# A change to a kernel

A Trainium2 kernel in raw Bass. Each change is traced through the code before it is run; then its result is given, and at the end why.

## The inputs

From the reference program:

~~~python
D_MODEL = 1024
BATCH = 1
SEQ = 2048
DEPTH = 2
CHUNK = 64
D_MIX = D_MODEL
N_GROUPS = 4
GROUP_W = D_MIX // N_GROUPS
HEAD_DIM = 64
N_HEADS_G = GROUP_W // HEAD_DIM
FOX_BLOCK = 128
SWA_WINDOW = 128
SWA_CHUNKS = SWA_WINDOW // CHUNK
SWA_KV_HEADS = 2
KV_W = SWA_KV_HEADS * HEAD_DIM
RWKV_LORA = 64
RWKV_PRE = 3 * GROUP_W + 2 * RWKV_LORA
CONV_WIDTH = 3
ROPE_THETA = 10000.0
EPS = 1e-6
RWKV_LN_EPS = 64e-5
IN_COLS = (GROUP_W, GROUP_W, GROUP_W, N_HEADS_G, GROUP_W,
           RWKV_PRE, GROUP_W,
           GROUP_W, KV_W, KV_W, GROUP_W,
           GROUP_W, GROUP_W, GROUP_W, GROUP_W)
D_IN = 3 * GROUP_W + N_HEADS_G + GROUP_W + RWKV_PRE + GROUP_W + GROUP_W + 2 * KV_W + GROUP_W + 4 * GROUP_W
kernel_name = "hybrid_fox_rwkv7_swa_shortconv_trunk"
_drawn_inputs = setup_inputs
def setup_inputs(seed: int = 0) -> dict:
    key = jax.random.key(seed)
    ks = jax.random.split(key, 24)
    f32 = jnp.float32
    L = DEPTH
    def nrm(k, shape, scale):
        return jax.random.normal(k, shape, f32) * scale
    return {
        "x": nrm(ks[0], (BATCH, SEQ, D_MODEL), 1.0),
        "norm_g": 1.0 + nrm(ks[1], (L, D_MODEL), 0.02),
        "w_in": nrm(ks[2], (L, D_MODEL, D_IN), D_MODEL ** -0.5),
        "fox_b_f": 2.0 + nrm(ks[3], (L, N_HEADS_G), 0.5),
        "fox_q_norm": 1.0 + nrm(ks[4], (L, HEAD_DIM), 0.02),
        "fox_k_norm": 1.0 + nrm(ks[5], (L, HEAD_DIM), 0.02),
        "rwkv_mu": jax.random.uniform(ks[6], (L, RWKV_PRE), f32),
        "rwkv_w0": -3.0 + nrm(ks[7], (L, GROUP_W), 0.5),
        "rwkv_w_up": nrm(ks[8], (L, RWKV_LORA, GROUP_W), 0.1 * RWKV_LORA ** -0.5),
        "rwkv_a0": nrm(ks[9], (L, GROUP_W), 0.1),
        "rwkv_a_up": nrm(ks[10], (L, RWKV_LORA, GROUP_W), 0.5 * RWKV_LORA ** -0.5),
        "rwkv_k_k": 0.85 + nrm(ks[11], (L, GROUP_W), 0.05),
        "rwkv_k_a": 1.0 + nrm(ks[12], (L, GROUP_W), 0.05),
        "rwkv_r_k": nrm(ks[13], (L, N_HEADS_G, HEAD_DIM), 0.1),
        "rwkv_ln_g": 1.0 + nrm(ks[14], (L, GROUP_W), 0.02),
        "rwkv_ln_b": nrm(ks[15], (L, GROUP_W), 0.02),
        "swa_sinks": nrm(ks[16], (L, N_HEADS_G), 0.5),
        "swa_q_norm": 1.0 + nrm(ks[17], (L, HEAD_DIM), 0.02),
        "swa_k_norm": 1.0 + nrm(ks[18], (L, HEAD_DIM), 0.02),
        "conv_w": nrm(ks[19], (L, CONV_WIDTH, GROUP_W), CONV_WIDTH ** -0.5),
        "w_out": nrm(ks[20], (L, D_MIX, D_MODEL), D_MIX ** -0.5),
    }
def setup_inputs(seed=0):
    import zlib
    import numpy as np
    out = dict(_drawn_inputs(seed))
    spreads = {}
    factors = {'fox_q_norm': 8.0,
     'fox_k_norm': 8.0,
     'rwkv_w_up': 8.0,
     'rwkv_a0': 3.029,
     'rwkv_k_k': 4.39,
     'rwkv_ln_g': 7.222,
     'rwkv_ln_b': 6.724,
     'swa_sinks': 8.0,
     'swa_q_norm': 8.0,
     'swa_k_norm': 8.0}
    for name, (base, spread) in spreads.items():
        noise = np.random.default_rng([zlib.crc32(name.encode()), seed]).standard_normal(out[name].shape)
        drawn = base * np.exp(spread * noise) if base else spread * noise
        out[name] = __import__('jax').numpy.asarray(drawn.astype(out[name].dtype))
    for name, factor in factors.items():
        out[name] = (out[name] * factor).astype(out[name].dtype)
    return out
~~~

## The kernel

This version passes the check below. Parts that the changes do not touch are left out, as marked.

~~~python
import concourse.bass as bass
from concourse import mybir
from contextlib import ExitStack
import numpy as np
F32 = mybir.dt.float32
F32R = mybir.dt.float32r
BF16 = mybir.dt.bfloat16
ALU = mybir.AluOpType
ACT = mybir.ActivationFunctionType
AX = mybir.AxisListType
L, T, DM = 2, 2048, 1024
GW, HD, NH = 256, 64, 4
DIN = 3972
KC = DM // 128
TB = 512
NB = T // TB
NT = T // 128
PAD = 64
CH = 64
R_FQ, R_FK, R_FV, R_FF, R_FG = 0, 256, 512, 768, 772
R_PRE, R_RG, R_SQ, R_SK, R_SV, R_SG = 1028, 1924, 2180, 2436, 2564, 2692
# ... lines 22 to 26 left out
def take(eng, sem, n):
    eng.wait_ge(sem, n)
    eng.sem_inc(sem, -n)
class Phase:
# ... lines 31 to 37 left out
    def sb(self, n, shape, dt=F32):
        return self.ctx.enter_context(self.nc.sbuf_tensor(f"{self.name}_{n}", shape, dt))
    def ps(self, n, shape, dt=F32):
        return self.ctx.enter_context(self.nc.psum_tensor(f"{self.name}_{n}", shape, dt))
    def sem(self, n):
        self.sems.append(self.nc.alloc_semaphore(f"{self.name}_{n}"))
        return self.sems[-1]
# ... lines 45 to 47 left out
def phase_load_x(nc, x, xT, consts, projT):
    with ExitStack() as ctx:
        P = Phase(nc, ctx, "lx")
        ident = P.sb("ident", [128, 128])
        xin, xo = P.sb("xin", [128, DM]), P.sb("xo", [128, KC, 128])
        zero = P.sb("zero", [128, PAD])
        pt = P.ps("pt", [128, KC, 128])
        c_in, x_in, t_done, o_rdy, st, z_rdy, z_st = (P.sem(n) for n in ("c_in", "x_in", "t_done", "o_rdy", "st", "z_rdy", "z_st"))
# ... lines 56 to 83 left out
def phase_store_x(nc, xT, out, consts):
    with ExitStack() as ctx:
        P = Phase(nc, ctx, "sx")
        ident = P.sb("ident", [128, 128])
        xin, xo = P.sb("xin", [128, KC, 128]), P.sb("xo", [128, DM])
        pt = P.ps("pt", [128, KC, 128])
        c_in, x_in, t_done, o_rdy, st = (P.sem(n) for n in ("c_in", "x_in", "t_done", "o_rdy", "st"))
# ... lines 91 to 112 left out
def phase_project(nc, l, xT, w_in, par, consts, projT):
    with ExitStack() as ctx:
        P = Phase(nc, ctx, "pj")
# ... lines 116 to 127 left out
        c_in, c_rdy, sq_rdy, ss_rdy, ss_free, var_rdy, sd_rdy, h_rdy, hi_rdy, sq_free, h_all = (
            P.sem(n) for n in ("c_in", "c_rdy", "sq_rdy", "ss_rdy", "ss_free", "var_rdy", "sd_rdy", "h_rdy", "hi_rdy", "sq_free", "h_all"))
# ... lines 130 to 142 left out
        def pairs(eng, body):
# ... lines 144 to 147 left out
            last = R_FG + (DIN - R_FG) // 256 * 256
# ... lines 149 to 151 left out
        def _(sp):
# ... lines 153 to 158 left out
            def body(r0, r1, m1):
                for q, r, m in ((0, r0, 128), (1, r1, m1)):
                    take(sp, raw_free[q], 1)
                    sp.dma_start(raw[q][:, :, 0:m], wl[:, bass.ds(r, m)].rearrange("(k p) c -> p k c", p=128)).then_inc(raw_in[q], 16)
                for q, r, m in ((0, r0, 128), (1, r1, m1)):
                    for b in range(NB):
                        take(sp, stage_rdy[b % 2], 1)
                        sp.dma_start(projT[bass.ds(r, m), PAD + b * TB:PAD + (b + 1) * TB], stage[b % 2][0:m, :]).then_inc(stage_st[b % 2], 16)
# ... lines 167 to 170 left out
        def _(act):
# ... lines 172 to 180 left out
            def body(r0, r1, m1):
                for q, m in ((0, 128), (1, m1)):
                    take(act, raw_in[q], 16)
                    take(act, w_free[q], 1)
                    nc.scalar.activation(w_hi[q][:, :, 0:m], raw[q][:, :, 0:m], ACT.Copy).then_inc(whi_rdy[q], 1)
            pairs(act, body)
        @block.gpsimd
        def _(pool):
# ... lines 189 to 198 left out
            def body(r0, r1, m1):
                for q, m in ((0, 128), (1, m1)):
                    take(pool, whi_rdy[q], 1)
                    ins = nc.gpsimd.tensor_tensor(w_lo[q][:, :, 0:m], raw[q][:, :, 0:m], w_hi[q][:, :, 0:m].bitcast(F32), ALU.subtract)
                    ins.then_inc(w_rdy[q], 1)
                    pool.drain().then_inc(raw_free[q], 1)
            pairs(pool, body)
        @block.tensor
        def _(pe):
# ... lines 208 to 219 left out
            def body(r0, r1, m1):
                for q, m in ((0, 128), (1, m1)):
                    take(pe, w_rdy[q], 1)
                    for b in range(NB):
                        take(pe, acc_free[b % 2], 1)
                        for k in range(KC):
                            cols = slice(b * TB, (b + 1) * TB)
                            nc.tensor.matmul(acc[b % 2][0:m, :], w_hi[q][:, k, 0:m], h_hi[:, k, cols], start=(k == 0), stop=False)
                            nc.tensor.matmul(acc[b % 2][0:m, :], w_hi[q][:, k, 0:m], h_lo[:, k, cols], start=False, stop=False)
                            ins = nc.tensor.matmul(acc[b % 2][0:m, :], w_lo[q][:, k, 0:m], h_hi[:, k, cols], start=False, stop=(k == KC - 1))
                        ins.then_inc(acc_rdy[b % 2], 1)
                    pe.drain().then_inc(w_free[q], 1)
            pairs(pe, body)
        @block.vector
        def _(v):
            v.wait_ge(c_in, 32)
            v.sem_inc(ss_free, 1)
            v.sem_inc(acc_free[0], 1)
            v.sem_inc(acc_free[1], 1)
            with v.Fori(0, NB // 2) as i:
                for q in range(2):
                    take(v, ss_rdy, 1)
                    nc.vector.tensor_scalar(rst[:], ss[:], 1.0 / DM, EPS, ALU.mult, ALU.add).then_inc(var_rdy, 1)
                    take(v, sd_rdy, 1)
                    nc.vector.reciprocal(rst[:], rst[:]).then_inc(ss_free, 1)
# ... lines 245 to 249 left out
            def body(r0, r1, m1):
                for q, m in ((0, 128), (1, m1)):
                    for b in range(NB):
                        take(v, acc_rdy[b % 2], 1)
                        take(v, stage_st[b % 2], 16)
                        nc.vector.tensor_copy(stage[b % 2][0:m, :], acc[b % 2][0:m, :]).then_inc(stage_rdy[b % 2], 1)
                        v.drain().then_inc(acc_free[b % 2], 1)
            v.sem_inc(stage_st[0], 16)
            v.sem_inc(stage_st[1], 16)
            pairs(v, body)
def phase_rwkv_prep(nc, l, projT, par, lora, consts, rw, pend):
    with ExitStack() as ctx:
        P = Phase(nc, ctx, "rp")
# ... lines 263 to 270 left out
        pw, pa, pk, pb = (P.ps(n, [128, 2, TB]) for n in ("pw", "pa", "pk", "pb"))
        c_in, p_in, xs_rdy, th_rdy, lora_rdy, t_rdy, cum_rdy, exp_rdy, sqk_rdy, ssk_rdy, sdk_rdy, rk_rdy, bs_rdy, out_rdy, st, pre_free, pst = (
            P.sem(n) for n in ("c_in", "p_in", "xs_rdy", "th_rdy", "lora_rdy", "t_rdy", "cum_rdy", "exp_rdy", "sqk_rdy", "ssk_rdy", "sdk_rdy", "rk_rdy", "bs_rdy", "out_rdy", "st", "pre_free", "pst"))
        half_rdy = P.sem("half_rdy")
        block = ctx.enter_context(nc.Block())
        @block.sync
        def _(sp):
# ... lines 278 to 281 left out
            with sp.Fori(0, NB) as i:
                take(sp, pre_free, 1)
                sp.dma_start(pre[:], projT[R_PRE:R_PRE + 896, bass.ds(i * TB + (PAD - 1), TB + 1)].rearrange("(k p) t -> p k t", p=128)).then_inc(p_in, 16)
                take(sp, out_rdy, 1)
                for n, buf in enumerate((b["ta"], b["tr"], b["tb"], b["tk"], xs[:, 4:6, :], b["bv"])):
                    sp.dma_start(rw[n * GW:(n + 1) * GW, bass.ds(i * TB, TB)].rearrange("(k p) t -> p k t", p=128), buf[:, :, :]).then_inc(st, 16)
                sp.wait_ge(st, 96)
                sp.sem_inc(st, -96)
                sp.sem_inc(pre_free, 1)
# ... lines 291 to 293 left out
        def _(v):
            v.wait_ge(c_in, 64)
            nc.vector.tensor_scalar(half[:], pars[:], 0.5, None, ALU.mult).then_inc(half_rdy, 1)
            v.sem_inc(pre_free, 1)
            V = nc.vector
            r_, k_, v_ = xs[:, 0:2, :], xs[:, 2:4, :], xs[:, 4:6, :]
            with v.Fori(0, NB) as i:
# ... lines 301 to 319 left out
                V.tensor_tensor(b["cmp"][:], b["cum"][:], b["lw"][:], ALU.subtract).then_inc(cum_rdy, 1)
# ... lines 321 to 347 left out
        def _(act):
            act.wait_ge(half_rdy, 1)
            A = nc.scalar.activation
            with act.Fori(0, NB) as i:
                take(act, xs_rdy, 1)
                A(th[:], xs[0:64, 6, :], ACT.Tanh).then_inc(th_rdy, 1)
# ... lines 354 to 358 left out
                ins.then_inc(t_rdy, 1)
# ... lines 360 to 362 left out
                A(b["pq"][:], b["cmp"][:], ACT.Exp).then_inc(exp_rdy, 1)
                take(act, ssk_rdy, 1)
                A(b["nrm"][:], pk[:], ACT.Sqrt).then_inc(sdk_rdy, 1)
        @block.tensor
        def _(pe):
            pe.wait_ge(c_in, 64)
            M = nc.tensor.matmul
# ... lines 370 to 384 left out
def phase_rwkv_scan(nc, l, rw, pend, consts, masks, mixT):
    with ExitStack() as ctx:
        P = Phase(nc, ctx, "rs")
        ident = P.sb("ident", [128, 128])
# ... lines 389 to 401 left out
        S = P.sb("S", [64, 2, NH, 64])
        yst = P.sb("yst", [64, NH, 128])
        bk = P.ps("bk", [128, 8, 512])
        def bank(i, w=128):
# ... lines 406 to 408 left out
        sems = ("c_in", "i_in", "tok", "n_rdy", "mb", "mk", "tok_ev", "d_rdy", "x1_rdy", "ak_rdy", "p2_m", "p2t_m", "p2_a", "p2_d", "s3a", "s3d", "p4_a", "x2_d", "s4a", "s4d", "p8_a", "x3_d",
                "s5", "x4", "s6a", "s6d", "x4_a", "y_d", "s7", "x5", "s8a", "s8d", "x5_a", "y2_d", "s9", "x6", "q_m", "q_a", "wz_m", "wz_d", "g_m", "g_d", "s_m", "s_d", "s2_m", "s2_d", "y_m", "y_a", "y_st", "in_free", "i_ok", "p4t_d", "y_ev")
        s = {n: P.sem(n) for n in sems}
# ... lines 412 to 414 left out
        def _(sp):
            sp.dma_start(ident[:], consts[:, 0:128]).then_inc(s["c_in"], 16)
            sp.dma_start(mk[:], masks.rearrange("p (k t) -> p k t", t=128)[:, 0:6, :]).then_inc(s["c_in"], 16)
            sp.dma_start(pe_all[:], pend.rearrange("(h c) n -> c h n", c=64)).then_inc(s["c_in"], 16)
            with sp.Fori(0, NT) as t:
# ... lines 420 to 427 left out
                sp.dma_start(mixT[GW:2 * GW, cols].rearrange("(h c) t -> c h t", c=64), yst[:]).then_inc(s["y_st"], 16)
            sp.wait_ge(s["y_st"], 16)
        @block.tensor
        def _(pe):
            pe.wait_ge(s["c_in"], 48)
            pe.wait_ge(s["i_ok"], 1)
            M, Tr = nc.tensor.matmul, nc.tensor.transpose
# ... lines 435 to 538 left out
        def _(v):
# ... lines 540 to 545 left out
            v.sem_inc(s["in_free"], 1)
# ... lines 547 to 549 left out
            with v.Fori(0, NT) as t:
# ... lines 551 to 555 left out
                V.tensor_tensor(Dt[:], two34[:, :, 0, :], mask(3), ALU.mult).then_inc(s["d_rdy"], 1)
# ... lines 557 to 567 left out
                V.tensor_tensor(x1[:], two34[:, :, 1, :], px[:, :, 1, :], ALU.add).then_inc(s["x2_d"], 1)
# ... lines 569 to 586 left out
                v.sem_inc(s["in_free"], 1)
# ... lines 588 to 593 left out
        def _(act):
            act.wait_ge(s["i_ok"], 2)
            act.sem_inc(s["y_st"], 16)
            act.sem_inc(s["y_ev"], 1)
            C = nc.scalar.copy
            def tk(n, c=1):
                take(act, s[n], c)
            with act.Fori(0, NT) as t:
# ... lines 602 to 625 left out
def phase_head_norm(nc, l, projT, par, consts, rope, fa):
    with ExitStack() as ctx:
        P = Phase(nc, ctx, "hn")
        pars, gsc = P.sb("pars", [128, NPAR]), P.sb("gsc", [128, 7])
        bones, perm = P.sb("bones", [128, 128]), P.sb("perm", [128, 128])
        cs = P.sb("cs", [128, 2, T])
        x, sq, rs, sw = (P.sb(n, [128, T]) for n in ("x", "sq", "rs", "sw"))
        f, g, one, F4 = P.sb("f", [4, T]), P.sb("g", [4, T]), P.sb("one", [4, T]), P.sb("F4", [4, 4, T])
        ss, pr = P.ps("ss", [128, T]), P.ps("pr", [128, T])
        names = ("c_in", "f_in", "z_rdy", "e_rdy", "F_rdy", "F_st", "x_in", "sq_rdy", "ss_rdy", "v_rdy", "r_rdy", "y_rdy", "sw_rdy", "o_rdy", "st", "x_free")
        s = {n: P.sem(n) for n in names}
        block = ctx.enter_context(nc.Block())
        def tiles(eng, body):
            with eng.Fori(0, 4) as i:
                body(i * 128, i, False)
            with eng.Fori(0, 3) as i:
                body(i * 128 + R_SQ, i + 4, True)
        @block.sync
        def _(sp):
# ... lines 645 to 648 left out
            sp.dma_start(f[:], projT[R_FF:R_FF + 4, PAD:PAD + T]).then_inc(s["f_in"], 16)
            def body(row, j, rot):
                take(sp, s["x_free"], 1)
                sp.dma_start(x[:], projT[bass.ds(row, 128), PAD:PAD + T]).then_inc(s["x_in"], 16)
                take(sp, s["o_rdy"], 1)
                sp.dma_start(projT[bass.ds(row, 128), PAD:PAD + T], x[:]).then_inc(s["st"], 16)
                take(sp, s["st"], 16)
                sp.sem_inc(s["x_free"], 1)
            tiles(sp, body)
# ... lines 658 to 661 left out
        def _(act):
            A = nc.scalar.activation
            take(act, s["z_rdy"], 1)
            A(g[:], g[:], ACT.Exp, scale=-1.0)
            act.drain()
            A(g[:], g[:], ACT.Ln, bias=1.0).then_inc(s["e_rdy"], 1)
            def body(row, j, rot):
                take(act, s["x_in"], 16)
                A(sq[:], x[:], ACT.Square).then_inc(s["sq_rdy"], 1)
                take(act, s["v_rdy"], 1)
                A(rs[:], rs[:], ACT.Ln)
                act.drain()
                A(rs[:], rs[:], ACT.Exp, scale=-0.5).then_inc(s["r_rdy"], 1)
            tiles(act, body)
        @block.tensor
        def _(pe):
            pe.wait_ge(s["c_in"], 64)
            def body(row, j, rot):
                take(pe, s["sq_rdy"], 1)
                for c in range(NB):
                    ins = nc.tensor.matmul(ss[:, c * TB:(c + 1) * TB], bones[:], sq[:, c * TB:(c + 1) * TB], start=True, stop=True)
                ins.then_inc(s["ss_rdy"], 1)
                if rot:
                    take(pe, s["y_rdy"], 1)
                    for c in range(NB):
                        ins = nc.tensor.matmul(pr[:, c * TB:(c + 1) * TB], perm[:], x[:, c * TB:(c + 1) * TB], start=True, stop=True)
                    ins.then_inc(s["sw_rdy"], 1)
            tiles(pe, body)
        @block.vector
        def _(v):
            V = nc.vector
            v.wait_ge(s["c_in"], 64)
            v.sem_inc(s["x_free"], 1)
            V.tensor_copy(gsc[:], pars[:, C_GN:C_GN + 7])
            v.drain()
            for c in (0, 4):
                V.tensor_scalar(gsc[:, c:c + 2], gsc[:, c:c + 2], HD ** -0.5, None, ALU.mult)
            take(v, s["f_in"], 16)
            V.tensor_scalar(f[:], f[:], pars[0:4, C_BF:C_BF + 1], None, ALU.add)
# ... lines 701 to 705 left out
            V.scalar_tensor_tensor(f[:], f[:], 0.0, g[:], ALU.min, ALU.subtract)
            v.drain()
            V.tensor_tensor_scan(F4[:, 0, :], one[:], f[:], 0.0, ALU.mult, ALU.add)
            v.drain()
            V.tensor_scalar(F4[:, 3, :], F4[:, 0, :], -1.0, None, ALU.mult).then_inc(s["F_rdy"], 1)
            def body(row, j, rot):
                take(v, s["ss_rdy"], 1)
                V.tensor_scalar(rs[:], ss[:], 1.0 / HD, EPS, ALU.mult, ALU.add).then_inc(s["v_rdy"], 1)
                take(v, s["r_rdy"], 1)
                ins = V.scalar_tensor_tensor(x[:], x[:], gsc[:, bass.ds(j, 1)], rs[:], ALU.mult, ALU.mult)
                if not rot:
                    ins.then_inc(s["o_rdy"], 1)
                    return
                v.drain().then_inc(s["y_rdy"], 1)
                take(v, s["sw_rdy"], 1)
                V.tensor_tensor(sw[:], pr[:], cs[:, 1, :], ALU.mult)
                V.tensor_tensor(x[:], x[:], cs[:, 0, :], ALU.mult)
                v.drain()
                V.tensor_tensor(x[:], x[:], sw[:], ALU.add).then_inc(s["o_rdy"], 1)
            tiles(v, body)
def phase_fox(nc, l, projT, fa, consts, mixT):
    with ExitStack() as ctx:
        P = Phase(nc, ctx, "fx")
        ident, cm = P.sb("ident", [128, 128]), P.sb("cm", [128, 128])
# ... lines 730 to 747 stand in the diff
            sp.dma_start(cm[:], consts[:, 1024:1152]).then_inc(s["c_in"], 16)
            with sp.Fori(0, NH) as h:
                take(sp, s["in_free"], 1)
                tok = slice(PAD, PAD + T)
                sp.dma_start(vc[:], projT[bass.ds(h * HD + R_FV, HD), tok]).then_inc(s["in"], 16)
                sp.dma_start(qs[0:64, :], projT[bass.ds(h * HD, HD), tok]).then_inc(s["in"], 16)
                sp.dma_start(ks[0:64, :], projT[bass.ds(h * HD + R_FK, HD), tok]).then_inc(s["in"], 16)
                sp.dma_start(qs[64:66, :], fa[bass.ds(h * 4, 2), :]).then_inc(s["in"], 16)
                sp.dma_start(ks[64:66, :], fa[bass.ds(h * 4 + 2, 2), :]).then_inc(s["in"], 16)
# ... lines 757 to 807 stand in the diff
            V = nc.vector
            v.wait_ge(s["c_in"], 32)
            V.tensor_copy(identb[:], ident[:])
# ... lines 811 to 854 stand in the diff
    with ExitStack() as ctx:
        P = Phase(nc, ctx, "sw")
        KW = 192
# ... lines 858 to 968 stand in the diff
        pars, bones = P.sb("pars", [128, NPAR]), P.sb("bones", [128, 128])
        wo_hi, wo_lo = P.sb("wo_hi", [128, KC, DM], F32R), P.sb("wo_lo", [128, KC, DM], F32R)
        raw = P.sb("raw", [128, DM])
        y, g, th = (P.sb(n, [128, KC, TB]) for n in ("y", "g", "th"))
        cv = P.sb("cv", [128, 3, 2, TB + 2])
        bv, sq = P.sb("bv", [128, 2, TB]), P.sb("sq", [128, 2, TB])
        m_hi, m_lo = P.sb("m_hi", [128, KC, TB], F32R), P.sb("m_lo", [128, KC, TB], F32R)
        stage = [P.sb(f"stage{q}", [128, TB]) for q in range(2)]
        pm, pv = P.ps("pm", [128, 2, TB]), P.ps("pv", [128, 2, TB])
        acc = [P.ps(f"acc{q}", [128, TB]) for q in range(2)]
        names = ("c_in", "raw_in", "raw_free", "rhi", "w_all", "y_in", "y_free", "g_in", "cv_in", "th_rdy", "u_rdy", "pm_rdy", "sq_rdy", "pv_rdy", "v_rdy", "r_rdy", "mix_rdy", "hi_rdy", "lo_rdy", "m_free", "x_st", "x_free", "x_in", "st_all", "y_in2")
        s = {n: P.sem(n) for n in names}
        acc_rdy = [P.sem(f"acc_rdy{q}") for q in range(2)]
        acc_free = [P.sem(f"acc_free{q}") for q in range(2)]
        stage_in = [P.sem(f"stage_in{q}") for q in range(2)]
        stage_rdy = [P.sem(f"stage_rdy{q}") for q in range(2)]
        stage_st = [P.sem(f"stage_st{q}") for q in range(2)]
        block = ctx.enter_context(nc.Block())
        wl = lay(w_out, l)
        @block.sync
        def _(sp):
            sp.dma_start(pars[:], lay(par, l)).then_inc(s["c_in"], 16)
            sp.dma_start(bones[:], consts[:, 256:384]).then_inc(s["c_in"], 16)
            def load_block(i):
                cols, pcols = bass.ds(i * TB, TB), bass.ds(i * TB + PAD, TB)
                take(sp, s["y_free"], 1)
                sp.dma_start(y[:, 0:6, :], mixT[0:768, cols].rearrange("(k p) t -> p k t", p=128)).then_inc(s["y_in"], 16)
                sp.dma_start(bv[:], rw[5 * GW:6 * GW, cols].rearrange("(k p) t -> p k t", p=128)).then_inc(s["y_in"], 16)
                for n, r in enumerate((R_CB, R_CC, R_CX)):
                    sp.dma_start(cv[:, n], projT[r:r + GW, bass.ds(i * TB + (PAD - 2), TB + 2)].rearrange("(k p) t -> p k t", p=128)).then_inc(s["y_in"], 16)
                for n, r in enumerate((R_FG, R_RG, R_SG, R_CG)):
                    sp.dma_start(g[:, 2 * n:2 * n + 2, :], projT[r:r + GW, pcols].rearrange("(k p) t -> p k t", p=128)).then_inc(s["g_in"], 16)
            with sp.Fori(0, KC) as k:
                take(sp, s["raw_free"], 1)
                sp.dma_start(raw[:], wl[bass.ds(k * 128, 128), :]).then_inc(s["raw_in"], 16)
            with sp.Fori(0, NB) as i:
                load_block(i)
                cols = bass.ds(i * TB, TB)
# ... lines 1007 to 1020 left out
        def _(act):
            A = nc.scalar.activation
            with act.Fori(0, KC) as k:
                take(act, s["raw_in"], 16)
                A(wo_hi[:, bass.ds(k, 1), :].rearrange("p a n -> p (a n)"), raw[:], ACT.Copy).then_inc(s["rhi"], 1)
            with act.Fori(0, NB) as i:
                take(act, s["g_in"], 64)
                A(th[:], g[:], ACT.Tanh, scale=0.5).then_inc(s["th_rdy"], 1)
                take(act, s["v_rdy"], 1)
                A(sq[:], sq[:], ACT.Ln)
                act.drain()
                A(sq[:], sq[:], ACT.Exp, scale=-0.5).then_inc(s["r_rdy"], 1)
                take(act, s["mix_rdy"], 1)
                take(act, s["m_free"], 1)
                A(m_hi[:], y[:], ACT.Copy).then_inc(s["hi_rdy"], 1)
        @block.gpsimd
        def _(pool):
            pool.sem_inc(s["raw_free"], 1)
            with pool.Fori(0, KC) as k:
                take(pool, s["rhi"], 1)
                sl = wo_hi[:, bass.ds(k, 1), :].rearrange("p a n -> p (a n)")
                nc.gpsimd.tensor_tensor(wo_lo[:, bass.ds(k, 1), :].rearrange("p a n -> p (a n)"), raw[:], sl.bitcast(F32), ALU.subtract).then_inc(s["raw_free"], 1)
            pool.drain().then_inc(s["w_all"], 1)
            pool.sem_inc(s["y_free"], 1)
            with pool.Fori(0, NB) as i:
                take(pool, s["hi_rdy"], 1)
                nc.gpsimd.tensor_tensor(m_lo[:], y[:], m_hi[:].bitcast(F32), ALU.subtract).then_inc(s["lo_rdy"], 1)
                pool.drain().then_inc(s["y_free"], 1)
        @block.tensor
        def _(pe):
            M = nc.tensor.matmul
            pe.wait_ge(s["c_in"], 32)
            pe.wait_ge(s["w_all"], 1)
            pe.sem_inc(s["m_free"], 1)
            with pe.Fori(0, NB) as i:
# ... lines 1056 to 1060 left out
                for p in range(2):
                    ins = M(pv[:, p, :], bones[:], sq[:, p, :], start=True, stop=True)
# ... lines 1063 to 1075 left out
        def _(v):
            V = nc.vector
            v.wait_ge(s["c_in"], 32)
            for q in range(2):
                v.sem_inc(acc_free[q], 1)
                v.sem_inc(stage_st[q], 16)
            with v.Fori(0, NB) as i:
# ... lines 1083 to 1088 left out
                for w in (1, 0):
                    v.drain()
                    for p in range(2):
                        V.scalar_tensor_tensor(y[:, 6 + p, :], cv[:, 1, p, w:TB + w], pars[:, C_CW + 2 * w + p:C_CW + 2 * w + p + 1], y[:, 6 + p, :], ALU.mult, ALU.add)
# ... lines 1093 to 1095 left out
                V.scalar_tensor_tensor(y[:, 2:4, :], pm[:], -1.0 / HD, y[:, 2:4, :], ALU.mult, ALU.add)
# ... lines 1097 to 1099 left out
                V.tensor_scalar(sq[:], pv[:], 1.0 / HD, LN_EPS, ALU.mult, ALU.add).then_inc(s["v_rdy"], 1)
# ... lines 1101 to 1103 left out
                for p in range(2):
                    V.tensor_scalar(y[:, 2 + p, :], y[:, 2 + p, :], pars[:, C_LG + p:C_LG + p + 1], pars[:, C_LB + p:C_LB + p + 1], ALU.mult, ALU.add)
# ... lines 1106 to 1111 left out
                for d in range(KC):
# ... lines 1113 to 1115 left out
                    V.tensor_tensor(stage[q][:], acc[q][:], stage[q][:], ALU.add).then_inc(stage_rdy[q], 1)
                    v.drain().then_inc(acc_free[q], 1)
def hybrid_trunk(nc, x, w_in, w_out, par, lora, consts, masks, rope, out, layers=L, debug=None):
    def dram(n, shape):
        return nc.dram_tensor(n, shape, F32, kind="ExternalOutput" if debug else "Internal").ap()
    xT, mixT = dram("xT", (DM, T)), dram("mixT", (DM, T))
    projT = dram("projT", (DIN, PAD + T))
# ... lines 1123 to 1155 left out
def pack_parameters(a):
# ... lines 1157 to 1163 left out
    parts = [cols(n) for n in ("norm_g", "rwkv_mu", "rwkv_w0", "rwkv_a0", "rwkv_k_k", "rwkv_k_a", "rwkv_r_k", "rwkv_ln_g", "rwkv_ln_b")]
# ... lines 1165 to 1184 left out
~~~

## The check

Each version is built for the chip and then run in the instruction-level simulator with its race detector on. The run must end, and the outputs must be finite and agree with the reference within bounds. A version can fail by a data race, a semaphore race, a deadlock, NaN or inf, wrong values, a read of memory that it has not written, or a refusal by the build. The simulator fills memory that was never written with NaN and refuses most reads of bytes that still belong to an earlier tile.

## Change 1, to the kernel above

~~~diff
--- before.py
+++ after.py
@@ -730,18 +730,31 @@
         identb, cmb = P.sb("identb", [128, 128], BF16), P.sb("cmb", [128, 128], BF16)
         qs, ks, vc = P.sb("qs", [66, T]), P.sb("ks", [66, T]), P.sb("vc", [64, T])
         vs = P.sb("vs", [128, NT, HD])
-        prob = [P.sb(f"prob{q}", [128, T]) for q in range(2)]
-        pts = P.sb("pts", [128, NT, 128])
-        nm, ls, on = P.sb("nm", [128, 2]), P.sb("ls", [128, 2]), P.sb("on", [128, HD])
+        UK = 8
+        prob = [P.sb(f"prob{q}", [128, UK * 128]) for q in range(3)]
+        pts = [P.sb(f"pts{q}", [128, UK, 128]) for q in range(2)]
+        nm, ls, sc, nr, lr = (P.sb(n, [128, 2, 2]) for n in ("nm", "ls", "sc", "nr", "lr"))
+        on = P.sb("on", [128, 2, HD])
         yo = P.sb("yo", [64, T])
-        S = P.ps("S", [128, T])
+        S = P.ps("S", [128, 2, UK * 128])
         pt = [P.ps(f"pt{q}", [128, 4, 128]) for q in range(2)]
         O, OT = P.ps("O", [128, 512]), P.ps("OT", [64, 512])
-        names = ("c_in", "cb_rdy", "in", "in_free", "v_tr", "v_ev", "s_rdy", "m_rdy", "p_rdy", "o_rdy", "on_rdy", "ot_rdy", "yo_rdy", "yo_st", "ot_free")
+        names = ("c_in", "cb_rdy", "in", "in_free", "v_tr", "v_ev", "s_rdy", "m_rdy", "d_rdy", "sc_rdy", "o_rdy", "o_free", "on_rdy", "ot_rdy", "yo_rdy", "yo_st", "ot_free")
         s = {n: P.sem(n) for n in names}
         pt_rdy = [P.sem(f"pt_rdy{q}") for q in range(2)]
         pt_free = [P.sem(f"pt_free{q}") for q in range(2)]
+        p_rdy, ls_rdy = P.sem("p_rdy"), P.sem("ls_rdy")
+        prob_free = [P.sem(f"prob_free{q}") for q in range(3)]
         block = ctx.enter_context(nc.Block())
+        units = []
+        for t in range(NT):
+            parts = [(0, t + 1)] if t < UK else [(0, UK), (UK, t + 1)]
+            units += [(t, p, a, b, p == len(parts) - 1) for p, (a, b) in enumerate(parts)]
+        NU = len(units)
+        assert NU % 6 == 0
+        def groups(u):
+            t, p, a, b, last = units[u]
+            return [(g, a + 4 * g, min(a + 4 * g + 4, b)) for g in range((b - a + 3) // 4)]
         @block.sync
         def _(sp):
             sp.dma_start(ident[:], consts[:, 0:128]).then_inc(s["c_in"], 16)
@@ -757,51 +770,61 @@
                 take(sp, s["yo_rdy"], 1)
                 sp.dma_start(mixT[bass.ds(h * HD, HD), :], yo[:]).then_inc(s["yo_st"], 16)
             sp.wait_ge(s["yo_st"], 16)
-        def groups(t):
-            return [range(g, min(g + 4, t + 1)) for g in range(0, t + 1, 4)]
         @block.tensor
         def _(pe):
             M, Tr = nc.tensor.matmul, nc.tensor.transpose
             pe.wait_ge(s["c_in"], 32)
             pe.wait_ge(s["cb_rdy"], 1)
-            def qk(t):
-                n = (t + 1) * 128
+            def qk(u):
+                t, p, a, b, last = units[u]
+                n = (b - a) * 128
                 for c in range(0, n, 512):
                     w = min(512, n - c)
-                    M(S[:, c:c + w], qs[:, t * 128:(t + 1) * 128], ks[:, c:c + w], start=True, stop=(c + w < n))
-                M(S[:, n - 128:n], identb[:], cmb[:], start=False, stop=True).then_inc(s["s_rdy"], 1)
-            def pv(t, g, js, last):
-                take(pe, pt_free[g % 2], 1)
-                for j in js:
-                    ins = M(O[:, 0:HD], pts[:, j, :], vs[:, j, :], start=(j == 0), stop=(j == t))
+                    ins = M(S[:, u % 2, c:c + w], qs[:, t * 128:(t + 1) * 128], ks[:, a * 128 + c:a * 128 + c + w], start=True, stop=(c + w < n or not last))
+                if last:
+                    ins = M(S[:, u % 2, n - 128:n], identb[:], cmb[:], start=False, stop=True)
+                ins.then_inc(s["s_rdy"], 1)
+            def transpose_p(u):
+                t, p, a, b, last = units[u]
+                for g, j0, j1 in groups(u):
+                    for j in range(j0, j1):
+                        ins = Tr(pt[g][:, j - j0, :], prob[u % 3][:, (j - a) * 128:(j - a + 1) * 128], ident[:])
+                    ins.then_inc(pt_rdy[g], 1)
+                pe.drain().then_inc(prob_free[u % 3], 1)
+            def pv(u):
+                t, p, a, b, last = units[u]
+                if p == 0:
+                    take(pe, s["o_free"], 1)
+                for g, j0, j1 in groups(u):
+                    take(pe, pt_free[g], 1)
+                    for j in range(j0, j1):
+                        ins = M(O[:, p * HD:(p + 1) * HD], pts[u % 2][:, j - a, :], vs[:, j, :], start=(j == a), stop=(j == b - 1))
                 if last:
                     ins.then_inc(s["o_rdy"], 1)
-            def out_t():
+            def out_t(t):
                 take(pe, s["on_rdy"], 1)
                 take(pe, s["ot_free"], 1)
-                Tr(OT[:, 0:128], on[:], ident[:]).then_inc(s["ot_rdy"], 1)
+                Tr(OT[:, 0:128], on[:, t % 2, :], ident[:]).then_inc(s["ot_rdy"], 1)
             with pe.Fori(0, NH) as h:
                 take(pe, s["in"], 80)
                 for j in range(NT):
-                    ins = Tr(S[:, j * HD:(j + 1) * HD], vc[:, j * 128:(j + 1) * 128], ident[0:64, 0:64])
+                    ins = Tr(S[:, 0, j * HD:(j + 1) * HD], vc[:, j * 128:(j + 1) * 128], ident[0:64, 0:64])
                 ins.then_inc(s["v_tr"], 1)
                 take(pe, s["v_ev"], 1)
                 qk(0)
-                for t in range(NT):
-                    take(pe, s["p_rdy"], 1)
-                    if t + 1 < NT:
-                        qk(t + 1)
-                    if t > 0:
-                        out_t()
-                    gr = groups(t)
-                    for g, js in enumerate(gr):
-                        for j in js:
-                            ins = Tr(pt[g % 2][:, j % 4, :], prob[t % 2][:, j * 128:(j + 1) * 128], ident[:])
-                        ins.then_inc(pt_rdy[g % 2], 1)
-                        if g > 0:
-                            pv(t, g - 1, gr[g - 1], False)
-                    pv(t, len(gr) - 1, gr[-1], True)
-                out_t()
+                qk(1)
+                for u in range(NU):
+                    take(pe, p_rdy, 1)
+                    if u + 2 < NU:
+                        qk(u + 2)
+                    if u > 1 and units[u - 2][4]:
+                        out_t(units[u - 2][0])
+                    transpose_p(u)
+                    if u > 0:
+                        pv(u - 1)
+                out_t(units[NU - 2][0]) if units[NU - 2][4] else None
+                pv(NU - 1)
+                out_t(units[NU - 1][0])
                 pe.drain().then_inc(s["in_free"], 1)
         @block.vector
         def _(v):
@@ -811,44 +834,83 @@
             V.tensor_copy(cmb[:], cm[:])
             v.drain().then_inc(s["cb_rdy"], 1)
             v.sem_inc(s["in_free"], 1)
-            def row_max(t):
+            v.sem_inc(s["o_free"], 1)
+            def row_max(u):
+                t, p, a, b, last = units[u]
                 take(v, s["s_rdy"], 1)
-                V.tensor_reduce(nm[:, t % 2:t % 2 + 1], S[:, 0:(t + 1) * 128], AX.X, ALU.max, negate=True).then_inc(s["m_rdy"], 1)
+                V.tensor_reduce(nm[:, t % 2, p:p + 1], S[:, u % 2, 0:(b - a) * 128], AX.X, ALU.max, negate=True).then_inc(s["m_rdy"], 1)
+                if p == 1:
+                    v.drain()
+                    V.tensor_tensor(nr[:, t % 2, 0:1], nm[:, t % 2, 0:1], nm[:, t % 2, 1:2], ALU.min)
+                    v.drain()
+                    V.tensor_scalar(nr[:, t % 2, :], nm[:, t % 2, :], nr[:, t % 2, 0:1], -1.0, ALU.subtract, ALU.mult).then_inc(s["d_rdy"], 1)
+            def out_row(t):
+                q = t % 2
+                take(v, ls_rdy, 1)
+                take(v, s["o_rdy"], 1)
+                if t < UK:
+                    V.reciprocal(lr[:, q, 0:1], ls[:, q, 0:1])
+                    v.drain()
+                    V.tensor_scalar(on[:, q, :], O[:, 0:HD], lr[:, q, 0:1], None, ALU.mult).then_inc(s["on_rdy"], 1)
+                else:
+                    take(v, s["sc_rdy"], 1)
+                    V.tensor_tensor(lr[:, q, :], ls[:, q, :], sc[:, q, :], ALU.mult)
+                    v.drain()
+                    V.tensor_tensor(lr[:, q, 0:1], lr[:, q, 0:1], lr[:, q, 1:2], ALU.add)
+                    v.drain()
+                    V.reciprocal(lr[:, q, 0:1], lr[:, q, 0:1])
+                    v.drain()
+                    V.tensor_scalar(sc[:, q, :], sc[:, q, :], lr[:, q, 0:1], None, ALU.mult)
+                    v.drain()
+                    V.tensor_scalar(on[:, q, :], O[:, 0:HD], sc[:, q, 0:1], None, ALU.mult)
+                    v.drain()
+                    V.scalar_tensor_tensor(on[:, q, :], O[:, HD:2 * HD], sc[:, q, 1:2], on[:, q, :], ALU.mult, ALU.add).then_inc(s["on_rdy"], 1)
+                v.drain().then_inc(s["o_free"], 1)
             with v.Fori(0, NH) as h:
                 take(v, s["v_tr"], 1)
-                V.tensor_copy(vs[:], S[:, 0:NT * HD].rearrange("p (j c) -> p j c", j=NT)).then_inc(s["v_ev"], 1)
+                V.tensor_copy(vs[:], S[:, 0, 0:NT * HD].rearrange("p (j c) -> p j c", j=NT)).then_inc(s["v_ev"], 1)
                 row_max(0)
-                for t in range(NT):
-                    if t + 1 < NT:
-                        row_max(t + 1)
-                    for g, js in enumerate(groups(t)):
-                        take(v, pt_rdy[g % 2], 1)
-                        V.tensor_copy(pts[:, js[0]:js[-1] + 1, :], pt[g % 2][:, 0:len(js), :]).then_inc(pt_free[g % 2], 1)
-                    take(v, s["o_rdy"], 1)
-                    V.reciprocal(ls[:, t % 2:t % 2 + 1], ls[:, t % 2:t % 2 + 1])
-                    v.drain()
-                    V.tensor_scalar(on[:], O[:, 0:HD], ls[:, t % 2:t % 2 + 1], None, ALU.mult).then_inc(s["on_rdy"], 1)
+                for u in range(NU):
+                    if u + 1 < NU:
+                        row_max(u + 1)
+                    for g, j0, j1 in groups(u):
+                        take(v, pt_rdy[g], 1)
+                        V.tensor_copy(pts[u % 2][:, 4 * g:4 * g + j1 - j0, :], pt[g][:, 0:j1 - j0, :]).then_inc(pt_free[g], 1)
+                    if u > 0 and units[u - 1][4]:
+                        out_row(units[u - 1][0])
+                out_row(NT - 1)
         @block.scalar
         def _(act):
+            A = nc.scalar.activation
             act.sem_inc(s["yo_st"], 16)
             act.sem_inc(s["ot_free"], 1)
-            def exps(t):
+            for q in range(3):
+                act.sem_inc(prob_free[q], 1)
+            def exps(u):
+                t, p, a, b, last = units[u]
                 take(act, s["m_rdy"], 1)
-                n = (t + 1) * 128
-                nc.scalar.activation(prob[t % 2][:, 0:n], S[:, 0:n], ACT.Exp, bias=nm[:, t % 2:t % 2 + 1], accum_out=ls[:, t % 2:t % 2 + 1])
-                act.drain().then_inc(s["p_rdy"], 1)
+                take(act, prob_free[u % 3], 1)
+                n = (b - a) * 128
+                A(prob[u % 3][:, 0:n], S[:, u % 2, 0:n], ACT.Exp, bias=nm[:, t % 2, p:p + 1], accum_out=ls[:, t % 2, p:p + 1])
+                act.drain().then_inc(p_rdy, 1)
+                if last:
+                    if p == 1:
+                        take(act, s["d_rdy"], 1)
+                        A(sc[:, t % 2, :], nr[:, t % 2, :], ACT.Exp).then_inc(s["sc_rdy"], 1)
+                    act.sem_inc(ls_rdy, 1)
             def out_ev(t):
                 take(act, s["ot_rdy"], 1)
                 nc.scalar.copy(yo[:, t * 128:(t + 1) * 128], OT[:, 0:128]).then_inc(s["ot_free"], 1)
             with act.Fori(0, NH) as h:
                 exps(0)
-                for t in range(NT):
-                    if t == 1:
-                        take(act, s["yo_st"], 16)
-                    if t > 0:
-                        out_ev(t - 1)
-                    if t + 1 < NT:
-                        exps(t + 1)
+                take(act, s["yo_st"], 16)
+                for u in range(NU):
+                    if u + 1 < NU:
+                        exps(u + 1)
+                    if u > 1 and units[u - 2][4]:
+                        out_ev(units[u - 2][0])
+                if units[NU - 2][4]:
+                    out_ev(units[NU - 2][0])
                 out_ev(NT - 1)
                 act.drain().then_inc(s["yo_rdy"], 1)
 def phase_swa(nc, l, projT, par, consts, masks, mixT):
@@ -858,111 +920,150 @@
         ident, pars = P.sb("ident", [128, 128]), P.sb("pars", [128, NPAR])
         mks = P.sb("mks", [128, 2, KW])
         cur = P.sb("cur", [128, KW])
-        q, k, vc = P.sb("q", [64, NH, 128]), P.sb("k", [64, 2, KW]), P.sb("vc", [64, 2, KW])
-        va, vb = P.sb("va", [128, 2, HD]), P.sb("vb", [64, 2, HD])
-        sc, pb = P.sb("sc", [128, NH, KW]), P.sb("pb", [128, NH, KW])
-        mx, nm, es, ls = (P.sb(n, [128, NH]) for n in ("mx", "nm", "es", "ls"))
+        two = range(2)
+        q, k, vc = ([P.sb(f"{n}{e}", [64, w, c]) for e in two] for n, w, c in (("q", NH, 128), ("k", 2, KW), ("vc", 2, KW)))
+        va, vb = [P.sb(f"va{e}", [128, 2, HD]) for e in two], [P.sb(f"vb{e}", [64, 2, HD]) for e in two]
+        sc, pb = ([P.sb(f"{n}{e}", [128, NH, KW]) for e in two] for n in ("sc", "pb"))
+        mx, nm, es, ls = ([P.sb(f"{n}{e}", [128, NH]) for e in two] for n in ("mx", "nm", "es", "ls"))
         pa_t, pb_t = P.sb("pa_t", [128, NH, 128]), P.sb("pb_t", [64, NH, 128])
-        on, yo = P.sb("on", [128, NH * HD]), P.sb("yo", [128, 2, 128])
+        on, yo = [P.sb(f"on{e}", [128, NH * HD]) for e in two], [P.sb(f"yo{e}", [128, 2, 128]) for e in two]
         S = P.ps("S", [128, 2, 512])
         TA, TB_, O, V_, OT = P.ps("TA", [128, 512]), P.ps("TB", [64, 512]), P.ps("O", [128, 512]), P.ps("V", [128, 512]), P.ps("OT", [128, 512])
-        names = ("c_in", "in", "in_free", "s_rdy", "v_tr", "m_rdy", "p_rdy", "va_rdy", "t_rdy", "tt_rdy", "ta_d", "tb_a", "o_rdy", "on_rdy", "ot_rdy", "yo_rdy", "yo_st")
+        names = ("c_in", "s_rdy", "s_free", "v_tr", "v_ev", "m_rdy", "p_rdy", "t_rdy", "tt_rdy", "ta_d", "tb_a", "o_rdy", "on_rdy", "ot_rdy", "ot_free")
         s = {n: P.sem(n) for n in names}
+        s_in, in_free, yo_rdy, yo_st = ([P.sem(f"{n}{e}") for e in two] for n in ("in", "in_free", "yo_rdy", "yo_st"))
         block = ctx.enter_context(nc.Block())
+        def loop(eng, first, body):
+            first()
+            with eng.Fori(0, NT // 2 - 1) as i:
+                body(i * 2, 0, True)
+                body(i * 2 + 1, 1, True)
+            body(NT - 2, 0, True)
+            body(NT - 1, 1, False)
         @block.sync
         def _(sp):
             sp.dma_start(ident[:], consts[:, 0:128]).then_inc(s["c_in"], 16)
             sp.dma_start(pars[:], lay(par, l)).then_inc(s["c_in"], 16)
             sp.dma_start(mks[:], masks[:, 768:768 + 2 * KW].rearrange("p (k t) -> p k t", k=2)).then_inc(s["c_in"], 16)
-            with sp.Fori(0, NT) as t:
-                take(sp, s["in_free"], 1)
-                sp.dma_start(q[:], projT[R_SQ:R_SQ + GW, bass.ds(t * 128 + PAD, 128)].rearrange("(h c) t -> c h t", c=64)).then_inc(s["in"], 16)
-                sp.dma_start(k[:], projT[R_SK:R_SK + 128, bass.ds(t * 128 + (PAD - CH), KW)].rearrange("(h c) t -> c h t", c=64)).then_inc(s["in"], 16)
-                sp.dma_start(vc[:], projT[R_SV:R_SV + 128, bass.ds(t * 128 + (PAD - CH), KW)].rearrange("(h c) t -> c h t", c=64)).then_inc(s["in"], 16)
-                take(sp, s["yo_rdy"], 1)
-                sp.dma_start(mixT[2 * GW:3 * GW, bass.ds(t * 128, 128)].rearrange("(k p) t -> p k t", p=128), yo[:]).then_inc(s["yo_st"], 16)
-            sp.wait_ge(s["yo_st"], 16)
+            def load(t, e):
+                take(sp, in_free[e], 1)
+                sp.dma_start(q[e][:], projT[R_SQ:R_SQ + GW, bass.ds(t * 128 + PAD, 128)].rearrange("(h c) t -> c h t", c=64)).then_inc(s_in[e], 16)
+                sp.dma_start(k[e][:], projT[R_SK:R_SK + 128, bass.ds(t * 128 + (PAD - CH), KW)].rearrange("(h c) t -> c h t", c=64)).then_inc(s_in[e], 16)
+                sp.dma_start(vc[e][:], projT[R_SV:R_SV + 128, bass.ds(t * 128 + (PAD - CH), KW)].rearrange("(h c) t -> c h t", c=64)).then_inc(s_in[e], 16)
+            def store(t, e):
+                take(sp, yo_rdy[e], 1)
+                sp.dma_start(mixT[2 * GW:3 * GW, bass.ds(t * 128, 128)].rearrange("(k p) t -> p k t", p=128), yo[e][:]).then_inc(yo_st[e], 16)
+            load(0, 0)
+            load(1, 1)
+            with sp.Fori(0, NT // 2 - 1) as i:
+                for e in two:
+                    load(i * 2 + (2 + e), e)
+                    store(i * 2 + e, e)
+            for e in two:
+                store(NT - 2 + e, e)
+            for e in two:
+                sp.wait_ge(yo_st[e], 16)
         @block.tensor
         def _(pe):
             M, Tr = nc.tensor.matmul, nc.tensor.transpose
             pe.wait_ge(s["c_in"], 48)
-            with pe.Fori(0, NT) as t:
-                take(pe, s["in"], 48)
-                for h in range(NH):
-                    ins = M(S[:, h // 2, (h % 2) * KW:(h % 2 + 1) * KW], q[:, h, :], k[:, h // 2, :], start=True, stop=True)
+            def scores(e):
+                take(pe, s_in[e], 48)
+                take(pe, s["s_free"], 1)
+                for h in range(NH):
+                    ins = M(S[:, h // 2, (h % 2) * KW:(h % 2 + 1) * KW], q[e][:, h, :], k[e][:, h // 2, :], start=True, stop=True)
                 ins.then_inc(s["s_rdy"], 1)
-                for g in range(2):
-                    Tr(V_[:, g * HD:(g + 1) * HD], vc[:, g, 0:128], ident[0:64, 0:64])
-                for g in range(2):
-                    ins = Tr(V_[0:64, 128 + g * HD:128 + (g + 1) * HD], vc[:, g, 128:KW], ident[0:64, 0:64])
+                for g in two:
+                    Tr(V_[:, g * HD:(g + 1) * HD], vc[e][:, g, 0:128], ident[0:64, 0:64])
+                for g in two:
+                    ins = Tr(V_[0:64, 128 + g * HD:128 + (g + 1) * HD], vc[e][:, g, 128:KW], ident[0:64, 0:64])
                 ins.then_inc(s["v_tr"], 1)
-                pe.drain().then_inc(s["in_free"], 1)
+                pe.drain().then_inc(in_free[e], 1)
+            def body(t, e, nxt):
+                if nxt:
+                    scores(1 - e)
                 take(pe, s["p_rdy"], 1)
                 for h in range(NH):
-                    Tr(TA[:, h * 128:(h + 1) * 128], pb[:, h, 0:128], ident[:])
-                for h in range(NH):
-                    ins = Tr(TB_[:, h * 128:(h + 1) * 128], pb[:, h, 128:KW], ident[:])
+                    Tr(TA[:, h * 128:(h + 1) * 128], pb[e][:, h, 0:128], ident[:])
+                for h in range(NH):
+                    ins = Tr(TB_[:, h * 128:(h + 1) * 128], pb[e][:, h, 128:KW], ident[:])
                 ins.then_inc(s["t_rdy"], 1)
                 pe.drain().then_inc(s["tt_rdy"], 1)
+                take(pe, s["v_ev"], 1)
                 take(pe, s["ta_d"], 1)
                 take(pe, s["tb_a"], 1)
                 for h in range(NH):
-                    M(O[:, h * HD:(h + 1) * HD], pa_t[:, h, :], va[:, h // 2, :], start=True, stop=False)
-                    ins = M(O[:, h * HD:(h + 1) * HD], pb_t[:, h, :], vb[:, h // 2, :], start=False, stop=True)
+                    M(O[:, h * HD:(h + 1) * HD], pa_t[:, h, :], va[e][:, h // 2, :], start=True, stop=False)
+                    ins = M(O[:, h * HD:(h + 1) * HD], pb_t[:, h, :], vb[e][:, h // 2, :], start=False, stop=True)
                 ins.then_inc(s["o_rdy"], 1)
                 take(pe, s["on_rdy"], 1)
-                for p in range(2):
-                    ins = Tr(OT[:, p * 128:(p + 1) * 128], on[:, p * 128:(p + 1) * 128], ident[:])
+                take(pe, s["ot_free"], 1)
+                for p in two:
+                    ins = Tr(OT[:, p * 128:(p + 1) * 128], on[e][:, p * 128:(p + 1) * 128], ident[:])
                 ins.then_inc(s["ot_rdy"], 1)
+            loop(pe, lambda: scores(0), body)
         @block.vector
         def _(v):
             V = nc.vector
             v.wait_ge(s["c_in"], 48)
             V.tensor_copy(cur[:], mks[:, 0, :])
-            v.sem_inc(s["in_free"], 1)
+            for e in two:
+                v.sem_inc(in_free[e], 1)
+            v.sem_inc(s["s_free"], 1)
             v.drain()
             sink = pars[:, C_SINK:C_SINK + NH]
-            with v.Fori(0, NT) as t:
+            def maxima(e):
                 take(v, s["s_rdy"], 1)
-                V.tensor_tensor(sc[:].rearrange("p (b h) k -> p b h k", b=2), S[:, :, 0:2 * KW].rearrange("p b (h k) -> p b h k", h=2),
+                V.tensor_tensor(sc[e][:].rearrange("p (b h) k -> p b h k", b=2), S[:, :, 0:2 * KW].rearrange("p b (h k) -> p b h k", h=2),
                                 cur[:].rearrange("p (a b k) -> p a b k", a=1, b=1).to_broadcast([128, 2, 2, KW]), ALU.add)
-                v.drain()
+                v.drain().then_inc(s["s_free"], 1)
                 V.tensor_copy(cur[:], mks[:, 1, :])
-                V.tensor_reduce(mx[:], sc[:], AX.X, ALU.max)
-                v.drain()
-                V.tensor_tensor(mx[:], mx[:], sink, ALU.max)
-                v.drain()
-                V.tensor_scalar(nm[:], mx[:], -1.0, None, ALU.mult)
-                V.tensor_tensor(es[:], sink, mx[:], ALU.subtract)
+                V.tensor_reduce(mx[e][:], sc[e][:], AX.X, ALU.max)
+                v.drain()
+                V.tensor_tensor(mx[e][:], mx[e][:], sink, ALU.max)
+                v.drain()
+                V.tensor_scalar(nm[e][:], mx[e][:], -1.0, None, ALU.mult)
+                V.tensor_tensor(es[e][:], sink, mx[e][:], ALU.subtract)
                 v.drain().then_inc(s["m_rdy"], 1)
                 take(v, s["v_tr"], 1)
-                V.tensor_copy(va[:], V_[:, 0:128].rearrange("p (g c) -> p g c", g=2))
-                V.tensor_copy(vb[:], V_[0:64, 128:256].rearrange("p (g c) -> p g c", g=2))
+                V.tensor_copy(va[e][:], V_[:, 0:128].rearrange("p (g c) -> p g c", g=2))
+                V.tensor_copy(vb[e][:], V_[0:64, 128:256].rearrange("p (g c) -> p g c", g=2))
+                v.drain().then_inc(s["v_ev"], 1)
+            def body(t, e, nxt):
+                if nxt:
+                    maxima(1 - e)
                 take(v, s["t_rdy"], 1)
-                V.tensor_copy(pa_t[:], TA[:].rearrange("p (h q) -> p h q", h=NH))
-                v.drain().then_inc(s["ta_d"], 1)
-                V.tensor_tensor(ls[:], ls[:], es[:], ALU.add)
-                v.drain()
-                V.reciprocal(ls[:], ls[:])
+                V.tensor_copy(pa_t[:], TA[:].rearrange("p (h q) -> p h q", h=NH)).then_inc(s["ta_d"], 1)
+                V.tensor_tensor(ls[e][:], ls[e][:], es[e][:], ALU.add)
+                v.drain()
+                V.reciprocal(ls[e][:], ls[e][:])
                 v.drain()
                 take(v, s["o_rdy"], 1)
-                V.tensor_tensor(on[:].rearrange("p (h c) -> p h c", h=NH), O[:, 0:NH * HD].rearrange("p (h c) -> p h c", h=NH),
-                                ls[:].rearrange("p (h o) -> p h o", o=1).to_broadcast([128, NH, HD]), ALU.mult).then_inc(s["on_rdy"], 1)
+                V.tensor_tensor(on[e][:].rearrange("p (h c) -> p h c", h=NH), O[:, 0:NH * HD].rearrange("p (h c) -> p h c", h=NH),
+                                ls[e][:].rearrange("p (h o) -> p h o", o=1).to_broadcast([128, NH, HD]), ALU.mult).then_inc(s["on_rdy"], 1)
+            loop(v, lambda: maxima(0), body)
         @block.scalar
         def _(act):
             A = nc.scalar.activation
-            act.sem_inc(s["yo_st"], 16)
-            with act.Fori(0, NT) as t:
+            for e in two:
+                act.sem_inc(yo_st[e], 16)
+            act.sem_inc(s["ot_free"], 1)
+            def exps(e):
                 take(act, s["m_rdy"], 1)
-                A(es[:], es[:], ACT.Exp)
-                for h in range(NH):
-                    A(pb[:, h, :], sc[:, h, :], ACT.Exp, bias=nm[:, h:h + 1], accum_out=ls[:, h:h + 1])
+                A(es[e][:], es[e][:], ACT.Exp)
+                for h in range(NH):
+                    A(pb[e][:, h, :], sc[e][:, h, :], ACT.Exp, bias=nm[e][:, h:h + 1], accum_out=ls[e][:, h:h + 1])
                 act.drain().then_inc(s["p_rdy"], 1)
+            def body(t, e, nxt):
+                if nxt:
+                    exps(1 - e)
                 take(act, s["tt_rdy"], 1)
                 nc.scalar.copy(pb_t[:], TB_[:].rearrange("p (h q) -> p h q", h=NH)).then_inc(s["tb_a"], 1)
                 take(act, s["ot_rdy"], 1)
-                take(act, s["yo_st"], 16)
-                nc.scalar.copy(yo[:], OT[:, 0:256].rearrange("p (k q) -> p k q", k=2)).then_inc(s["yo_rdy"], 1)
+                take(act, yo_st[e], 16)
+                nc.scalar.copy(yo[e][:], OT[:, 0:256].rearrange("p (k q) -> p k q", k=2)).then_inc(yo_rdy[e], 1)
+                act.drain().then_inc(s["ot_free"], 1)
+            loop(act, lambda: exps(0), body)
 def phase_out(nc, l, projT, rw, w_out, par, consts, mixT, xT):
     with ExitStack() as ctx:
         P = Phase(nc, ctx, "ou")
~~~

### Trace

1. Diff, in order.
 - Fox buffers: `prob` becomes 3 × [128,1024], `pts` 2 × [128,8,128]; `nm, ls, sc, nr, lr` are [128,2,2]; `on` is [128,2,64]; `S` is [128,2,1024].
 - Fox semaphores: `d_rdy`, `sc_rdy`, `o_free`, `p_rdy`, `ls_rdy`, `prob_free[3]`; a `units` list and a new `groups(u)`.
 - Fox PE: `qk`, `transpose_p`, `pv`, `out_t`; scores now run two units ahead.
 - Fox vector: `row_max`, `out_row`. Fox scalar: `exps`, `out_ev`.
 - SWA: buffers doubled by `e`; new `s_free`, `v_ev`, `ot_free`; `s_in, in_free, yo_rdy, yo_st` doubled; `loop` with a peeled first and last step.
 - SWA PE, vector and scalar bodies restructured to run one tile ahead, and the sync loads two tiles ahead.

2. Units. t = 0..7 gives one unit each, and t = 8..15 gives (0,8) and (8,t+1). NU = 8 + 16 = 24, and 24 % 6 = 0, so the assert holds and the parities of `u % 2` and `u % 3` continue into the next head.

3. Fox PSUM. `S` is 2 × 1024 × 4 = 8 KiB, four banks; `pt` takes two, `O` and `OT` one each: eight. Each `qk` chunk is at most 512 columns, starting on a bank boundary. The mask matmul has `start=False` into the last chunk's written columns, while that chunk has stop False. Closed. `O` holds p=0 in columns 0:64 and p=1 in 64:128. The second `start=True` clears bits of the bank, not data, by the Trainium skill's PSUM page, and p=0 is already complete by then. Closed.

4. Can `qk(u + 2)` overwrite `S[:, u % 2]` while it is read? PE first takes `p_rdy` for u, incremented by the drain after `exps(u)`; `exps(u)` took `m_rdy` after the reduction of u. Both readers are finished. At a new head, the transposes into `S[:, 0]` follow the taking of `p_rdy` for unit 22. Closed.

5. `prob` and `pts`. `exps(u)` takes `prob_free[u % 3]`, returned by a PE drain after `transpose_p(u-3)`, and initialised to 1 for each slot. `pts[u % 2]` is rewritten after `pt_rdy` of u, whose PE transposes come after `pv(u-2)` in program order; matmuls complete in program order. `pt[g]` for u+1 is written by `transpose_p(u+1)` before `pv(u)` takes `pt_free[g]`. Is the vector still copying `pt[g]` of u then? Vector copies `pt[g]` of u only after `pt_rdy[g]`. PE goes from `transpose_p(u)` through `pv(u-1)`, which takes the `pt_free` counts of u-1, then iteration u+1: take `p_rdy`, `qk(u+3)`, possibly `out_t`, `transpose_p(u+1)`. Nothing there waits on the copy of u directly. For u=0: PE needs `p_rdy` of 1, from `exps(1)`, from `row_max(1)`, which vector issues before its copies of unit 0. So `transpose_p(1)` can write `pt[0]` while vector reads unit 0's copy. No increment between them orders the pair: an unordered PSUM write against a read in one bank.

6. The `ls` rows. `exps` writes `accum_out=ls[:, t % 2, p:p + 1]`; `out_row(t)` reads `ls[:, q, 0:1]` with q = t % 2. Can `exps(2)` overwrite row 0 before `out_row(0)`? Vector iteration u=1 runs `row_max(2)`, the copies of unit 1, then `out_row(0)`. `row_max(2)` needs `s_rdy` for unit 2, issued by PE in iteration 0 after `p_rdy` of 0. Scalar iteration u=1 runs `exps(2)`: it takes `m_rdy` from `row_max(2)` and `prob_free[2]`, initially 1. Neither waits for `out_row(0)`. Meanwhile `out_row(0)` waits for `o_rdy` from `pv(0)`, which PE issues only in iteration 1. A scalar write and a vector read of `ls[:, 0, 0:1]` are therefore unordered, and the denominator of row 0 may be that of row 2. `ls_rdy` and `o_rdy` order `exps(0)` before the read, but do not hold back `exps(2)`.

7. Other Fox statistics. `nm[:, t % 2]` is rewritten by `row_max(t+2)` after `s_rdy` of t+2, which for t < 8 follows `p_rdy` of t, so the bias read is over. `sc` is written by scalar for t and read after `sc_rdy`. `on` alternates two slots, and PE reads through `on_rdy`. No earlier fault there.

8. Counting semaphores. `qk(0)` and `qk(1)` may both raise `s_rdy` before vector takes one; the two increments come from one engine in order, and the first alone meets the first wait. A semaphore complaint is possible but less supported than the memory pairs above.

9. SWA, `V_`. PE `scores(0)` ends with transposes into `V_` and `v_tr`. PE `body` for tile 0 opens with `scores(1)`, whose waits are `s_in[1]` and `s_free`. Vector `maxima(0)` raises `s_free` at the drain after the `sc` addition, then does the maxima, and only afterwards takes `v_tr` and copies `va[0]` and `vb[0]` out of `V_`. The `take(pe, s["v_ev"], 1)` stands after `scores(1)` in program order. So the `V_` transposes of tile 1 may run before or during the copy of tile 0. The same bank is written by PE and read by vector with nothing between: a third unordered pair, repeating on every tile that has a next one.

10. SWA, remainder. `S` itself is guarded by `s_free`; `sc`, `pb` and `yo` alternate by `e`. `OT` is guarded by `ot_free`. The loop covers tiles 0..13 in the Fori, then 14 and 15; loads cover 0, 1 and 2..15. `cur` switches to mask 1 after tile 0. No deadlock appears: each new free semaphore starts at 1.

11. Weighing. Operands are legal and the waits progress, so neither a build refusal nor a hang is expected. The pairs in steps 5, 6 and 9 lack any ordering wait on every schedule. In step 6 the overwrite would probably also spoil values, but the detector should name the unordered accesses before any output comparison. A semaphore report over the multiply outstanding counts ranks second. The forecast is a data race, in the Fox phase.

Verdict before the run: it fails with a data race (chance of passing: 4 in 100).

### Result

The version failed with a data race.

~~~text
PsumBankConflict: PSUM bank conflict (core 0): PE WRITE(fx_pt0) and the earlier DVE READ(fx_pt0) both use PSUM bank 4, partitions 0-31, and nothing orders them: the earlier instruction is DVE instruction #704 and engine PE is only synchronized with DVE instructions through #703.
Prior Instruction I-3056 : DVE TensorCopy out=[dt.float32@fx_pts0_set:[[1024, 128], [1, 128]]] in=[dt.float32@fx_pt0_set:[[512, 128], [1, 128]]]  update:S[fx_pt_free0]++1
Current Instruction I-2451 :  PE Matmult out=[dt.float32@fx_pt0_set:[[512, 128], [1, 128]]] in=[dt.float32@fx_ident_set:[[128, 128], [1, 128]], dt.float32@fx_prob1_set:[[1024, 128], [1, 128]]] start_tensor_calc=True stop_tensor_calc=True is_transpose=True tile_size=(128, 128) tile_position=(0, 0) 
~~~

## Trying a fix

Step 5 found it: DVE #704 is the copy `fx_pt0` to `fx_pts0`; the PE transpose of `fx_prob1` rewrites bank 4 knowing DVE only through #703. A repair must count the copies before `transpose_p`. Steps 6 and 9 hold the same slip, in `ls` and `V_`.

~~~diff
--- before.py
+++ after.py
@@ -734,5 +734,5 @@
         prob = [P.sb(f"prob{q}", [128, UK * 128]) for q in range(3)]
         pts = [P.sb(f"pts{q}", [128, UK, 128]) for q in range(2)]
-        nm, ls, sc, nr, lr = (P.sb(n, [128, 2, 2]) for n in ("nm", "ls", "sc", "nr", "lr"))
+        nm, ls, sc, nr, lr = (P.sb(n, [128, 3, 2]) for n in ("nm", "ls", "sc", "nr", "lr"))
         on = P.sb("on", [128, 2, HD])
         yo = P.sb("yo", [64, T])
@@ -792,4 +792,7 @@
                     ins.then_inc(pt_rdy[g], 1)
                 pe.drain().then_inc(prob_free[u % 3], 1)
+            def copied(u):
+                for g, j0, j1 in groups(u):
+                    take(pe, pt_free[g], 1)
             def pv(u):
                 t, p, a, b, last = units[u]
@@ -797,5 +800,4 @@
                     take(pe, s["o_free"], 1)
                 for g, j0, j1 in groups(u):
-                    take(pe, pt_free[g], 1)
                     for j in range(j0, j1):
                         ins = M(O[:, p * HD:(p + 1) * HD], pts[u % 2][:, j - a, :], vs[:, j, :], start=(j == a), stop=(j == b - 1))
@@ -820,8 +822,11 @@
                     if u > 1 and units[u - 2][4]:
                         out_t(units[u - 2][0])
+                    if u > 0:
+                        copied(u - 1)
                     transpose_p(u)
                     if u > 0:
                         pv(u - 1)
                 out_t(units[NU - 2][0]) if units[NU - 2][4] else None
+                copied(NU - 1)
                 pv(NU - 1)
                 out_t(units[NU - 1][0])
@@ -850,10 +855,10 @@
                 take(v, s["o_rdy"], 1)
                 if t < UK:
-                    V.reciprocal(lr[:, q, 0:1], ls[:, q, 0:1])
+                    V.reciprocal(lr[:, q, 0:1], ls[:, t % 3, 0:1])
                     v.drain()
                     V.tensor_scalar(on[:, q, :], O[:, 0:HD], lr[:, q, 0:1], None, ALU.mult).then_inc(s["on_rdy"], 1)
                 else:
                     take(v, s["sc_rdy"], 1)
-                    V.tensor_tensor(lr[:, q, :], ls[:, q, :], sc[:, q, :], ALU.mult)
+                    V.tensor_tensor(lr[:, q, :], ls[:, t % 3, :], sc[:, q, :], ALU.mult)
                     v.drain()
                     V.tensor_tensor(lr[:, q, 0:1], lr[:, q, 0:1], lr[:, q, 1:2], ALU.add)
@@ -892,5 +897,5 @@
                 take(act, prob_free[u % 3], 1)
                 n = (b - a) * 128
-                A(prob[u % 3][:, 0:n], S[:, u % 2, 0:n], ACT.Exp, bias=nm[:, t % 2, p:p + 1], accum_out=ls[:, t % 2, p:p + 1])
+                A(prob[u % 3][:, 0:n], S[:, u % 2, 0:n], ACT.Exp, bias=nm[:, t % 2, p:p + 1], accum_out=ls[:, t % 3, p:p + 1])
                 act.drain().then_inc(p_rdy, 1)
                 if last:
@@ -981,4 +986,5 @@
                 pe.drain().then_inc(in_free[e], 1)
             def body(t, e, nxt):
+                take(pe, s["v_ev"], 1)
                 if nxt:
                     scores(1 - e)
@@ -990,5 +996,4 @@
                 ins.then_inc(s["t_rdy"], 1)
                 pe.drain().then_inc(s["tt_rdy"], 1)
-                take(pe, s["v_ev"], 1)
                 take(pe, s["ta_d"], 1)
                 take(pe, s["tb_a"], 1)
~~~

`copied(u - 1)` orders every earlier `pt` copy before the next transposes and still precedes `pv(u - 1)`. `row_max(u)` follows `out_row` of unit u-3, so three `ls` slots suffice. The earlier `v_ev` take guards `V_`. Each take keeps one matching increment, and no wait cycle appears; space grows by 8 bytes in five tensors. The remaining risk is an objection to outstanding counts such as `s_rdy`, or to `nr` being output and scalar at once. Chance of passing: 85 in 100.

The patched version passed the check.

The pass confirms that with the `pt` copies counted before `transpose_p`, no race is left that the check can see; not run on a chip. It cures the fault, and no copy overlaps a rewrite of its bank. No run tested the `ls` or `V_` hunk alone. The moved `v_ev` take also holds back tile 1's score matmuls, where guarding the `V_` transposes would do. Only `ls` needed the third slot, though five tensors grew.

## Why change 1 failed

The rule is the message's, and the Trainium skill's PSUM page states it for the chip: a TensorE write and a VectorE read of one bank and quadrant at once raise an error and spoil data. Overlap on a chip would do harm.

Before the change, every `pv(t, ...)` took `pt_free` before the next row's transposes; the change moved that take past them.

The trace in hindsight. Step 5 decided it; step 3's four banks for `S` agree with bank 4. Its example, units 0 and 1, is exact, but it leaves open what "possibly `out_t`" does. Where iteration u+1 calls `out_t`, PE takes the `on_rdy` that vector raises in `out_row` after its copies of unit u, so the pair is ordered there. It is exposed where that call is skipped: before `transpose_p(1)`, and before the transposes of the first part of rows 9 to 15, where `units[u - 2]` is not a last part.

Step 9 is false in "repeating on every tile that has a next one". From tile 1 on, PE has taken `on_rdy` in the previous body, and vector raises it after `maxima(1 - e)` has copied `V_`. Only tile 0's copy is exposed to `scores(1)`. Step 11's "on every schedule" holds for that pair at tile 0 alone.

Step 6's `ls` pair and step 9's tile 0 pair stand in the printed code, but the failing run stopped earlier and shows neither; the patched version cures both. It keeps the several outstanding `s_rdy` counts of step 8 and passed, so that doubt did not come true. No deciding step rested on left-out lines.

To carry over. When a software pipeline moves a consumer one iteration later, check whether the buffer's free-wait moved with it past the next write. Trace the first trip, and each trip that skips a conditional handshake, since there nothing else may cover the gap.
